# A change to a kernel

A Trainium2 kernel in Tile. Each change is traced through the code before it is run; then its result is given, and at the end why.

## The inputs

From the reference program:

~~~python
D_MODEL = 2048
BATCH = 1
SEQ = 1024
DEPTH = 1
N_META = 16
MIX_WIDTH = D_MODEL
CONV_HEADS = 8
CONV_CH = MIX_WIDTH // 2
CONV_K = 31
POOL_WINDOWS = (2, 4, 8, 16)
POOL_GROUPS = len(POOL_WINDOWS)
POOL_CH = MIX_WIDTH - CONV_CH
POOL_GROUP_CH = POOL_CH // POOL_GROUPS
IN_COLS = 2 * CONV_CH + POOL_CH
N_EXPERT_GROUPS = 4
EXPERTS_PER_GROUP = 8
N_EXPERTS = N_EXPERT_GROUPS * EXPERTS_PER_GROUP
TOP_K = 2
EXPERT_HIDDEN = D_MODEL // 4
EXPERT_BLOCK = 128
DEEPNORM_ALPHA = (2.0 * DEPTH) ** 0.25
DEEPNORM_BETA = (8.0 * DEPTH) ** -0.25
LN_EPS = 1e-5
kernel_name = "hymba_conformer_pool_hmoe_deepnorm"
_first_inputs = setup_inputs
_narrow_inputs = setup_inputs
~~~

The reference program's inputs, by name, type and shape:

~~~text
x: float32 [1, 1024, 2048]
meta_tokens: float32 [16, 2048]
ln_in_g: float32 [2048]
ln_in_b: float32 [2048]
w_in: float32 [1, 2048, 3072]
b_in: float32 [1, 3072]
conv_w: float32 [1, 31, 1, 1024]
conv_b: float32 [1, 1024]
conv_ln_g: float32 [1, 1024]
conv_ln_b: float32 [1, 1024]
pool_w: float32 [1, 4, 256, 256]
pool_b: float32 [1, 4, 256]
pool_scale: float32 [1, 1024]
w_out: float32 [1, 2048, 2048]
b_out: float32 [1, 2048]
ln_mix_g: float32 [1, 2048]
ln_mix_b: float32 [1, 2048]
router_group_w: float32 [1, 2048, 4]
router_group_b: float32 [1, 4]
router_expert_w: float32 [1, 2048, 32]
router_expert_b: float32 [1, 32]
w_gate: float32 [1, 32, 2048, 512]
w_up: float32 [1, 32, 2048, 512]
w_down: float32 [1, 32, 512, 2048]
ln_ffn_g: float32 [1, 2048]
ln_ffn_b: float32 [1, 2048]
~~~

## The kernel

This version passes the check below. Parts that the changes do not touch are left out, as marked.

~~~python
from collections import deque
from contextlib import ExitStack
import numpy as np
import concourse.bass as bass
import concourse.tile as tile
from concourse import mybir
from concourse._compat import with_exitstack
F32 = mybir.dt.float32
F32R = mybir.dt.float32r
BF = mybir.dt.bfloat16
I32 = mybir.dt.int32
U32 = mybir.dt.uint32
AF = mybir.ActivationFunctionType
OP = mybir.AluOpType
AX = mybir.AxisListType
D = 2048
SEQ = 1024
NM = 16
L = SEQ + NM
CC = 1024
TAPS = 31
WINDOWS = (2, 4, 8, 16)
NE = 32
EPG = 8
NG = 4
HID = 512
ALPHA = 2.0 ** 0.25
EPS = 1e-5
P = 128
PIECES = ((0, 256), (256, 528), (528, 1040))
SEGS = (((0, 256, 16),), ((256, 272, 0), (272, 528, 272)), ((528, 1040, 528),))
PTAPS = 8
NT = 14
# ... lines 34 to 40 stand in the diff
POOL_LO = 4
BLOCKS = ([((False, 0, 128), (False, 128, 96)), ((False, 0, 128), (True, 128, 64)), ((False, 0, 128), (True, 128, 32))]
          + [((False, 0, 128),)] * 4 + [((False, 0, 96),)] * 7 + [((True, 0, 64),)] * 5
          + [((True, 0, 48),)] * 3 + [((True, 0, 32),)] * 9)
_BIG = [4, 3, 5, 1, 6, 7, 8, 0, 9, 10, 11, 2, 12, 13]
PERM = [31]
for _i in range(17):
    PERM += [14 + _i] + _BIG[_i:_i + 1]
TGS = ((0, 3), (3, 6), (6, 8))
NONE = 1 << 20
@with_exitstack
def trunk_kernel(ctx, tc, xcat, gin, bin_, grow, brow, w_in, b_in, conv_w, conv_b, cln_g, cln_b,
                 pool_w, pool_b, pool_s, w_out, bo_row, lmg_c, lmb_c, lm_g, lm_b, wr, rb, w_gu, w_dn, lf_g, lf_b,
                 out, dbg=None, stop=None):
    nc = tc.nc
    ctx.enter_context(tc.manual_schedule())
    def fr(ap):
        return ap.bitcast(F32)
    def bc(ap_row, off, n, parts=P):
        return bass.AP(tensor=ap_row.tensor, offset=ap_row.offset + off, ap=[[0, parts], [1, n]])
    cst = ctx.enter_context(tc.tile_pool(name="cst", bufs=1))
    sm = ctx.enter_context(tc.tile_pool(name="sm", bufs=2))
    dr = ctx.enter_context(tc.tile_pool(name="dr", bufs=1, space=bass.MemoryType.DRAM))
    ps = ctx.enter_context(tc.tile_pool(name="ps", bufs=6, space=bass.MemoryType.PSUM))
    def mm():
        return ps.tile([P, 512], F32, name="mm", tag="mm")
    def ms():
        return ps.tile([P, 512], F32, name="ms", tag="ms", bufs=2)
# ... lines 69 to 71 left out
    h1d = dr.tile([SEQ, D], F32, name="h1d")
    tabd = dr.tile([(SEQ + P) * NE, 4], I32, name="tabd")
    yd = dr.tile([2 * SEQ, D], F32, name="yd")
    left = ExitStack()
    stream = left.enter_context(tc.tile_pool(name="stream", bufs=3))
    tp = left.enter_context(tc.tile_pool(name="tp", bufs=NT))
    lp = left.enter_context(tc.tile_pool(name="lp", bufs=3))
    mxs = ExitStack()
    mx = mxs.enter_context(tc.tile_pool(name="mx", bufs=1))
    right = ExitStack()
    hp = right.enter_context(tc.tile_pool(name="hp", bufs=1, side="right"))
    class Background:
        def __init__(self):
            self.q, self.late, self.now, self.credit = deque(), [], 0, 0.0
        def add(self, cost, f, *a):
            self.q.append((cost, f, a))
        def after(self, n, f, *a):
            self.late.append((self.now + n, f, a))
        def tick(self, gain, dt=5.2):
            self.now += dt
            while True:
                x = min(self.late, key=lambda x: x[0], default=None)
                if x is None or x[0] > self.now:
                    break
                self.late.remove(x)
                x[1](*x[2])
            self.credit += gain
            while self.q and self.credit > 0:
                c, f, a = self.q.popleft()
                self.credit -= c
                f(*a)
            if not self.q:
                self.credit = min(self.credit, 0.0)
# ... lines 105 to 108 left out
        def advance(self):
            if self.late:
                x = min(self.late, key=lambda x: x[0])
                self.late.remove(x)
                x[1](*x[2])
            else:
                self.force()
        def flush(self):
            while self.q or self.late:
                self.advance()
    bg = Background()
    topen = {}
    def tt(shape, dt=F32):
        while len(topen) >= NT:
            bg.advance()
# ... lines 124 to 126 left out
    def done(*ts):
        for t in ts:
            topen.pop(id(t))
    def col(src, n, name):
        t = cst.tile([P, n], F32, name=name)
        CL.append((t, src))
# ... lines 133 to 136 left out
    for q in range(3):
        hh.append(hp.tile([P, 4, L], F32R, name=f"hh{q}"))
        hl.append(hp.tile([P, 4, L], F32R, name=f"hl{q}"))
    xs_ = ExitStack()
    xsp = xs_.enter_context(tc.tile_pool(name="xsp", bufs=1, side="right"))
    LQ = deque((i, c) for i in range(3, 9) for c in range(4))
    def ln_load(i, cs=range(4)):
# ... lines 144 to 150 left out
        if i == 0:
            lt = [lp.tile([P, 14 + L], F32, name="l", tag="l") for _ in range(2)]
            XT[i] = [lt[c // 2][:, (c % 2) * 512:(c % 2 + 1) * 512] for c in range(4)]
        for c in cs:
# ... lines 155 to 157 left out
    def ln_pump():
        while LQ and len(topen) < NT:
# ... lines 160 to 164 left out
    jp = cst.tile([P, P], I32, name="jp")
# ... lines 166 to 173 left out
    CL.append((cwt, conv_w))
# ... lines 175 to 183 left out
    def aggr_ops(sts, mean, rs):
# ... lines 185 to 187 left out
        gi = sm.tile([P, m], I32, name=f"gi{m}", tag=f"gi{m}")
        v, var = nc.vector, mv[:, :, 1]
        ops = []
        def add(f, *a, **k):
            ops.append(lambda: f(*a, **k))
        if any(n < P for _, n in sts):
            add(v.memset, mv, 1.0)
        for i, (st, n) in enumerate(sts):
# ... lines 196 to 198 left out
        add(v.tensor_scalar, gi, ve.bitcast(I32), 1, None, op0=OP.arith_shift_right)
        add(v.tensor_scalar, rs.bitcast(I32), gi, -1, 0x5F3759DF, op0=OP.mult, op1=OP.add)
        for _ in range(3):
# ... lines 202 to 213 left out
    def ln_stats(i):
        n = NM if i == 0 else P
        LST[i] = (sm.tile([P, 4, 6], F32, name="st", tag="st", bufs=4), n)
        for c in range(4):
            nc.vector.bn_stats(out=LST[i][0][:n, c, :], in_=XT[i][c][:n])
    def ln_aggr(tiles):
        c0, c1 = CI[tiles[0]], CI[tiles[-1]] + 1
        aggr([LST[i] for i in tiles], xstat[:, 0, c0:c1], xstat[:, 1, c0:c1])
# ... lines 222 to 245 left out
    def ln_evac(tiles, k0, kn, p_):
        w = sum(NM if i == 0 else P for i in tiles)
        c0 = {1: 0, 0: 256}.get(tiles[0], NM + (tiles[0] - 1) * P)
# ... lines 249 to 262 left out
        hv = hh[q][:, kq:kq + kn, c0:c0 + w]
# ... lines 264 to 267 left out
        nc.gpsimd.tensor_tensor(hl[q][:, kq:kq + kn, c0:c0 + w], tv, fr(hv), op=OP.subtract)
        if (k0 + kn) % 4 == 0:
            done(*[XT[i][k0 // 4] for i in tiles if i not in (0, 1, 2)])
    class Stream:
        def __init__(self, srcs, raw_lead, split_lead, lo_engine):
            self.srcs, self.rl, self.sl, self.lo = srcs, raw_lead, split_lead, lo_engine
            self.raws, self.hl = {}, {}
            self.nr = self.ns = 0
            self.pools = (stream,)
        def load(self, last):
            while self.nr <= min(last, len(self.srcs) - 1):
                t = stream.tile([P, 1024], F32, name="raw", tag="raw")
                nc.sync.dma_start(t, self.srcs[self.nr])
                self.raws[self.nr] = t
                self.nr += 1
        def at(self, j, pop=True):
            while self.ns < min(j + self.sl + 1, 2 * len(self.srcs)):
                self.load(self.ns // 2 + self.rl)
                s = self.ns
                src = self.raws[s // 2][:, (s % 2) * 512:(s % 2 + 1) * 512]
# ... lines 288 to 294 left out
            return self.hl.pop(j) if pop else None
    lopen = []
    def ltile():
        while len([x for x in lopen if not x[0]]) >= 3:
            bg.advance()
        lopen.append([False])
# ... lines 301 to 306 left out
    s1 = Stream([w_in[c, h] for c, _ in order for h in range(2)], 2, 2,
# ... lines 308 to 325 left out
    def conv_pool_tap(c, j):
        if j == TAPS - PTAPS:
            VT[c, "pa"] = ltile()
        v, (a, _) = VT[c], VT[c, "pa"]
# ... lines 330 to 333 left out
        for h in range(2):
            t = tt([P, 512])
            nc.scalar.activation(t, v[:, j + h * 512:j + h * 512 + 512], AF.Copy, scale=w)
            bg.after(4.0, conv_pool_add, a[:, h * 512:(h + 1) * 512], t)
# ... lines 338 to 340 left out
    def conv_step(c, s):
# ... lines 342 to 344 left out
        if s == PTAPS - 1:
            VT[c, "open"][0] = True
            bg.after(8.0, conv_join, c)
    def conv_join(c):
        for h in range(2):
            co = tt([P, 512])
            nc.vector.tensor_tensor(co, pend[c][h], VT[c, "pa"][0][:, h * 512:(h + 1) * 512], op=OP.add)
            bg.after(8.0, conv_done, c, h, co)
        VT[c, "pa"][1][0] = True
    def conv_done(c, h, co):
# ... lines 355 to 360 left out
        if c == 7 and h == 1:
            bg.after(9.0, cln_start)
    def a_done(i):
        v, VT[i, "open"] = ltile()
        nc.vector.memset(v[:, :14], 0.0)
        for p_, segs in enumerate(SEGS):
            b0 = PIECES[p_][0]
            for c0, c1, t0 in segs:
                nc.scalar.activation(v[:, 14 + t0:14 + t0 + c1 - c0], PB[i, p_][:, c0 - b0:c1 - b0],
                                     AF.Identity, bias=bin_t[:, i:i + 1])
        VT[i] = v
    def glu(i):
        v = VT[i]
        for p_, (a0, a1) in enumerate(PIECES):
# ... lines 375 to 378 left out
            for c0, c1, t0 in SEGS[p_]:
                vs = v[:, 14 + t0:14 + t0 + c1 - c0]
                nc.vector.tensor_tensor(vs, vs, sg[:, c0 - a0:c1 - a0], op=OP.mult)
# ... lines 382 to 395 left out
    def cln_sq(c, h):
        x_ = cln_load(c, h)
        def s1_():
            nc.vector.tensor_tensor(x_, x_, MB[h], op=OP.subtract)
            bg.after(4.0, s2_)
        def s2_():
# ... lines 402 to 404 left out
            else:
                nc.scalar.activation(x_, x_, AF.Square)
                bg.after(4.0, s3_)
        def s3_():
            nc.gpsimd.tensor_tensor(conv_acc[h], conv_acc[h], x_, op=OP.add)
            done(x_)
            if c == 7:
                bg.after(9.0, cln_rstd, h)
        bg.after(4.0, s1_)
    def cln_rstd(h):
# ... lines 415 to 421 left out
        def part(c):
# ... lines 423 to 429 left out
            if c < 3:
                bg.after(5.0, part, c + 1)
# ... lines 432 to 435 left out
        bg.after(4.0, part, 0)
    def cln_apply(c, h):
        x_ = cln_load(c, h)
        def s1_():
            nc.vector.tensor_tensor(x_, x_, MB[h], op=OP.subtract)
            nc.vector.tensor_tensor(x_, x_, conv_acc[h], op=OP.mult)
            bg.after(4.0, s2_)
        def s2_():
            nc.scalar.activation(x_, x_, AF.Silu, scale=clg[:, c:c + 1], bias=clb[:, c:c + 1])
            bg.after(4.0, s3_)
# ... lines 446 to 449 left out
        bg.after(4.0, s1_)
# ... lines 451 to 458 left out
    def pool_weights(g):
        raw = tt([P, 2, 256])
        nc.sync.dma_start(raw, pool_w[g])
        h_ = tt([P, 2, 256], F32R)
        l_ = tt([P, 2, 256], F32R)
        nc.scalar.activation(h_, raw, AF.Copy)
        nc.vector.tensor_tensor(l_, raw, fr(h_), op=OP.subtract)
        done(raw)
        PW[g] = (h_, l_)
    def u_done(uc):
        u, VT["u", uc, "open"] = ltile()
        for p_, segs in enumerate(SEGS):
            b0 = PIECES[p_][0]
            for c0, c1, t0 in segs:
                nc.scalar.activation(u[:, t0:t0 + c1 - c0], PB[16 + uc, p_][:, c0 - b0:c1 - b0],
# ... lines 474 to 481 left out
    def pool_window(g, kk, h):
# ... lines 483 to 486 left out
        while span < w:
# ... lines 488 to 492 left out
            if src is not u:
# ... lines 494 to 501 left out
        def s2_():
            nc.vector.tensor_tensor(dl, src[:, :512], fr(dh), op=OP.subtract)
            done(src)
            if kk:
                bg.after(6.0, pool_mm, g, 0, h)
                bg.after(9.0, pool_mm, g, 1, h)
        bg.after(4.0, s2_)
        if h:
            VT["u", 2 * g + kk, "open"][0] = True
    def pool_mm(g, e, h):
        wh, wl = PW[g]
        p_ = mm()
        for kk in range(2):
            dh, dl = DT[g, kk, h]
            es = slice(e * P, (e + 1) * P)
# ... lines 517 to 524 left out
        bg.after(4.0, pool_out, c, h, p_)
    def pool_out(c, h, p_):
# ... lines 527 to 532 left out
        bg.after(4.0, store)
# ... lines 534 to 536 left out
    def ln_step(n, g):
# ... lines 538 to 548 left out
        elif f == 2:
# ... lines 550 to 552 left out
        elif f == 4:
            ln_aggr(nx)
        elif f in (5, 6, 7):
# ... lines 556 to 573 left out
    for g in range(8):
        if g % 2 == 0:
            ln_scale((1, 2), g // 2)
        T0.append(ln_turn((1, 2), 2 * g, 2, mm() if g < 6 else ms()))
    s1.at(0, pop=False)
    xs_.close()
    hp3 = right.enter_context(tc.tile_pool(name="hp3", bufs=1, side="right", reuse_waits="tile"))
    hh.append(hp3.tile([P, 4, L], F32R, name="hh3"))
    hl.append(hp3.tile([P, 4, L], F32R, name="hl3"))
# ... lines 583 to 585 left out
    s2 = Stream([w_out[dc, kp] for _ in TGS for dc in range(4) for kp in (0, 1, 2, 3, 7, 6, 5, 4)],
                2, 2, lambda s_: (nc.gpsimd if s_ % 4 == 1 else nc.vector))
    def y_need(k, t1):
        for h in range(2):
            if h * 512 < t1:
                while (k, h) not in ydone:
                    bg.advance()
# ... lines 593 to 601 left out
    for pi, (c, pcs) in enumerate(order):
        for p_ in pcs:
            PB[c, p_] = mm()
        while ln_q and ln_q[0][0] <= (0, 0, 1, 1, 3)[min(pi, 4)]:
            ln_step(*ln_q.popleft())
        for q in range(4):
            wh, wl = s1.at(j)
            for kk in range(4):
                k = 4 * q + kk
                ks = slice(kk * P, (kk + 1) * P)
# ... lines 612 to 621 left out
            if ln_q and (pi > 0 or q > 0) and pi < 4:
                for _ in range(2):
                    if ln_q and ln_q[0][0] <= pi // 2 * 2 + 1:
                        ln_step(*ln_q.popleft())
            if pi + 1 == len(order) and q == 1:
# ... lines 627 to 630 left out
                s2.at(0, pop=False)
            if q < 3:
                bg.tick(5.1 * len(pcs) / 3)
        if pi + 1 == len(order):
            break
        if pcs[-1] == 2:
            if c < 8:
                a_done(c)
            elif c < 16:
                glu(c - 8)
            else:
                u_done(c - 16)
        bg.tick(5.1 * len(pcs) / 3)
    if stop == "p1":
        u_done(UORD[-1])
        bg.flush()
        with ExitStack() as e_:
            b_ = e_.enter_context(tc.tile_pool(name="dbgp", bufs=1))
            for k in range(16):
                for h in range(2):
                    t_ = tt([P, 512])
                    nc.sync.dma_start(t_, ysp[k, :, h * 512:(h + 1) * 512])
                    nc.sync.dma_start(dbg["y"][k, :, h * 512:(h + 1) * 512], t_)
                    done(t_)
        right.close()
        mxs.close()
        left.close()
        return
    nc.vector.tensor_scalar(xars[:, 0], xstat[:, 1, :], ALPHA, None, op0=OP.mult)
    nc.vector.scalar_tensor_tensor(xars[:, 1], xstat[:, 0, :], -1.0, xars[:, 0], op0=OP.mult, op1=OP.mult)
# ... lines 661 to 667 stand in the diff
    ordt = rt.tile([P, 32], I32, name="ordt")
    ovb = rt.tile([P, NOV], I32, name="ovb")
    ove = rt.tile([P, NOV], I32, name="ove")
# ... lines 671 to 681 stand in the diff
            YT[q] = tuple(ya.tile([P, 4, 384], F32R, name=f"y{s_}{q}") for s_ in "hl")
        r = YR.pop((g, k))
        n = r.shape[-1]
        yh, yl = YT[q]
# ... lines 686 to 692 stand in the diff
        nc.sync.dma_start(bp, bass.AP(tensor=browd.tensor, offset=browd.offset + dc * 512,
                                      ap=[[0, P], [1, 512]]))
        for ti in range(*TGS[g]):
            x_ = tt([P, 512])
            nc.sync.dma_start(x_, xcat[NM + ti * P:NM + (ti + 1) * P, dc * 512:(dc + 1) * 512])
            T2[ti] = (x_, gp, bp)
    def resid(ti, step):
        x_, gp, bp = T2[ti]
        if step == 0:
            nc.scalar.activation(x_, x_, AF.Identity, bias=xars[:, 1, CI[1 + ti]:CI[1 + ti] + 1],
                                 scale=xars[:, 0, CI[1 + ti]:CI[1 + ti] + 1])
        elif step == 1:
            nc.vector.tensor_tensor(x_, x_, gp, op=OP.mult)
        else:
# ... lines 707 to 722 stand in the diff
        done(T2[ti][0])
        if (ti < TGS[2][0]) or dc < 3:
            nc.vector.bn_stats(out=ST2[ti][:, dc, :], in_=sl)
            g = next(g for g in range(3) if ti < TGS[g][1])
            bg.after(1.5 + 2.0 * (ti - TGS[g][0]), h1_transpose, g, ti, dc)
    def sml(shape, name, dt=F32):
        n = shape[0]
        t = sm2.tile([P, max(n, 3)] + list(shape[1:]), dt, name=name, tag=name, bufs=1)
        return t[:, :n]
    MS, GM, LG = {}, {}, {}
    READY, ROUTED = [0, 0, 0], [False] * 3
    TR, RT = ms(), ms()
    def mix_stats(g):
        tis = range(*TGS[g])
        n = len(tis)
        m = sml([3, 3], "mst")[:, :, :n]
        aggr([(ST2[ti], P) for ti in tis], m[:, 0], m[:, 1])
        nc.vector.scalar_tensor_tensor(m[:, 2], m[:, 0], -1.0, m[:, 1], op0=OP.mult, op1=OP.mult)
        for i, ti in enumerate(tis):
            MS[ti] = [m[:, r, i:i + 1] for r in range(3)]
        ready(g)
    def mix_load(g, dc):
        a_, b_ = tt([P, 512]), tt([P, 512])
        nc.sync.dma_start(a_, bc(lm_g, dc * 512, 512))
        nc.sync.dma_start(b_, bc(lm_b, dc * 512, 512))
        GM[g, dc] = (a_, b_)
    def mix_affine(g, ti, dc):
        sl = S2[ti][:, dc * 512:(dc + 1) * 512]
        mean, rs, nb = MS[ti]
        gm, bm = GM[g, dc]
        nc.scalar.activation(sl, sl, AF.Identity, bias=nb, scale=rs)
        def s1_():
            nc.vector.tensor_tensor(sl, sl, gm, op=OP.mult)
            bg.after(1.5, s2_)
        def s2_():
            nc.gpsimd.tensor_tensor(sl, sl, bm, op=OP.add)
            if ti + 1 == TGS[g][1]:
                done(gm, bm)
            if dc == 3:
                bg.after(2.0, h1_store, ti)
# ... lines 763 to 769 stand in the diff
            k = 4 * q + kk
            nc.tensor.transpose(p_[:, kk * P:(kk + 1) * P], S2[ti][:, k * P:(k + 1) * P], ident)
        ht = tt([P, 512])
        nc.scalar.activation(ht, p_, AF.Copy)
# ... lines 774 to 780 stand in the diff
        i = ti - TGS[g][0]
        lg = RT[:, i * 40:(i + 1) * 40]
        if g not in LG:
            LG[g] = 0
            n = 40 * (TGS[g][1] - TGS[g][0])
            nc.tensor.matmul(RT[:, :n], zt, zt[:, :n], start=True, stop=False)
        LG[g] += 1
        last = LG[g] == 4 * (TGS[g][1] - TGS[g][0])
        for kk in range(4):
            nc.tensor.matmul(lg, ht[:, kk * P:(kk + 1) * P], wrt[:, 4 * q + kk, :],
                             start=False, stop=last and kk == 3)
        done(ht)
        if last:
            ready(g)
    def ready(g):
        READY[g] += 1
        if READY[g] == 2 and g < 2:
            bg.after(2.5, route, g)
    def route(g):
# ... lines 800 to 806 stand in the diff
        n = len(tis)
        raw = RT[:, :120].rearrange("p (t c) -> p t c", t=3)[:, :n]
        lg = sml([n, 40], "lg")
        for t, ti in enumerate(tis):
            nc.vector.scalar_tensor_tensor(lg[:, t], c12[:, 0], MS[ti][2], c12[:, 1], op0=OP.mult, op1=OP.add)
        for t, ti in enumerate(tis):
            nc.vector.scalar_tensor_tensor(lg[:, t], raw[:, t], MS[ti][1], lg[:, t], op0=OP.mult, op1=OP.add)
        yield
        rk = RT[:, 128:224].rearrange("p (t c) -> p t c", t=3)[:, :n]
        gm, gi, m8, mi = sml([n, 8], "gm"), sml([n, 8], "gi", U32), sml([n, 8], "m8"), sml([n, 8], "mi", U32)
        for t in range(n):
            nc.vector.max(out=gm[:, t], in_=lg[:, t, :8])
            nc.vector.max_index(out=gi[:, t], in_max=gm[:, t], in_values=lg[:, t, :8])
        gf = sml([n, 1], "gf")
        nc.vector.tensor_copy(gf, gi[:, :, 0:1])
        mk = sml([n, NG], "mk")
        nc.vector.tensor_tensor(mk, iot[:, None, :NG].to_broadcast([P, n, NG]), gf.to_broadcast([P, n, NG]),
                                op=OP.is_equal)
        yield
# ... lines 826 to 847 left out
        for t in range(n):
            terms = [(ones_b, oacc)] * (g > 0) + [(ones_b, ob[:, s_]) for s_ in range(t)] + [(tri, ob[:, t])]
            for i, (a_, b_) in enumerate(terms):
# ... lines 851 to 858 left out
        nc.vector.tensor_reduce(out=rr, in_=te.rearrange("p t (k e) -> p t k e", k=2), axis=AX.X, op=OP.add)
        ds_ = sml([n, 2], "ds", I32)
        nc.vector.scalar_tensor_tensor(ds_, rr, float(NE), eid, op0=OP.mult, op1=OP.add)
        rn = sml([n, 4], "rn")
        nc.vector.reciprocal(rn, sn[:, :, :4])
        nc.vector.tensor_tensor(rn, rn, sp[:, :, :4], op=OP.mult)
        den = sml([n, 1], "den")
        nc.vector.tensor_reduce(out=den, in_=rn, axis=AX.X, op=OP.add)
        nc.vector.reciprocal(den, den)
        i0 = tis[0]
        nc.vector.tensor_tensor(ent[:, i0:i0 + n, 0, 2:3].bitcast(F32), sn[:, :, 4:5], den, op=OP.mult)
        nc.vector.tensor_tensor(ent[:, i0:i0 + n, 1, 2:3].bitcast(F32), sp[:, :, 4:5], den, op=OP.mult)
        yield
        for t, ti in enumerate(tis):
            for k in range(2):
                nc.gpsimd.memset(spacer, 0.0)
                SC.append(nc.gpsimd.indirect_dma_start(
                    out=tabd, out_offset=bass.IndirectOffsetOnAxis(ap=ds_[:, t, k:k + 1], axis=0),
                    in_=ent[:, ti, k, :], in_offset=None))
# ... lines 878 to 890 stand in the diff
    zt = rc.tile([1, P], F32, name="zt")
    iot = rc.tile([P, 32], F32, name="iot")
    oacc = rc.tile([P, 32], BF, name="oacc")
    tri = rc.tile([P, P], BF, name="tri")
    ones_b = rc.tile([P, P], BF, name="ones_b")
    ent = rc.tile([P, 8, 2, 4], I32, name="ent")
    def router_setup():
        nc.sync.dma_start(wrt, wr)
        nc.vector.memset(zt, 0.0)
        lgc, lbc, rbt, t2 = (sml([1, n], x)[:, 0] for n, x in ((16, "lgc"), (16, "lbc"), (40, "rbt"), (40, "t2")))
        nc.sync.dma_start(lgc, lmg_c)
        nc.sync.dma_start(lbc, lmb_c)
        nc.sync.dma_start(rbt, bc(rb, 0, 40))
        ones = tt([P, P])
        nc.vector.memset(ones, 1.0)
        def fold(src, dst):
            for h_ in range(2):
                w_ = tt([P, 8, 40])
                ks = slice(8 * h_, 8 * h_ + 8)
                nc.vector.tensor_tensor(w_, wrt[:, ks], src[:, ks, None].to_broadcast([P, 8, 40]), op=OP.mult)
                nc.vector.tensor_reduce(out=t2 if h_ else dst, in_=w_.rearrange("p k e -> p e k"), axis=AX.X, op=OP.add)
                if h_:
                    nc.vector.tensor_tensor(dst, dst, t2, op=OP.add)
                if src is lgc:
                    nc.vector.tensor_copy(wrt[:, ks], w_)
                done(w_)
        def sums():
            cv = c12.rearrange("p a c -> p (a c)")
            nc.tensor.matmul(TR[:, :80], ones, cv, start=True, stop=True)
            nc.vector.tensor_copy(cv, TR[:, :80])
            done(ones)
            nc.vector.tensor_tensor(c12[:, 1], c12[:, 1], rbt, op=OP.add)
            nc.vector.memset(c12[:, 1, 4:8], -1.0e30)
        bg.after(4.0, fold, lbc, c12[:, 1])
        bg.after(8.0, fold, lgc, c12[:, 0])
        bg.after(14.0, sums)
        nc.gpsimd.iota(iot, pattern=[[1, 32]], base=0, channel_multiplier=0,
                       allow_small_or_imprecise_dtypes=True)
        nc.vector.tensor_scalar(tri, jp, 0.0, None, op0=OP.is_gt)
        nc.vector.memset(ones_b, 1.0)
        nc.gpsimd.memset(ent, 0)
        nc.gpsimd.iota(ent[:, :, :, 0], pattern=[[P, 8], [0, 2]], base=0, channel_multiplier=1)
# ... lines 933 to 939 stand in the diff
        done(fill)
    def resid_setup():
        b_, c_ = (sml([1, 16], x)[:, 0] for x in ("ba", "bb"))
        nc.sync.dma_start(b_, brow.rearrange("(p a) -> p a", p=P))
        nc.sync.dma_start(c_, bo_row.rearrange("(p a) -> p a", p=P))
        nc.vector.scalar_tensor_tensor(b_, b_, ALPHA, c_, op0=OP.mult, op1=OP.add)
        nc.sync.dma_start(browd, b_)
    def finish(g):
        bg.add(2.0, mix_stats, g)
        bg.add(0.0, mix_load, g, 0)
        for dc in range(4):
            if dc < 3:
                bg.add(0.0, mix_load, g, dc + 1)
            for ti in range(*TGS[g]):
                bg.add(0.8, mix_affine, g, ti, dc)
    y_split(0, KORD[0])
    y_split(0, KORD[1])
    u_done(UORD[-1])
    j = 0
    for g, (i0, i1) in enumerate(TGS):
        nt = i1 - i0
        for dc in range(4):
            if (g, dc) != (0, 0):
                resid_load(g, dc)
            po = [mm() for _ in range(nt)]
            for n, k in enumerate(KORD):
# ... lines 966 to 972 left out
                        resid_load(g, dc)
                    if n == 6:
                        router_setup()
                wh, wl = s2.at(j)
                j += 1
                yh, yl = YT[k // 4]
                kq = k % 4
                for t_ in range(nt):
                    a_, b_ = yh[:, kq, t_ * P:(t_ + 1) * P], yl[:, kq, t_ * P:(t_ + 1) * P]
                    nc.tensor.matmul(po[t_], a_, wh, start=n == 0, stop=False)
                    nc.tensor.matmul(po[t_], a_, wl, start=False, stop=False)
                    nc.tensor.matmul(po[t_], b_, wh, start=False, stop=n == 15)
                for t_ in range(nt):
                    if n - 6 - t_ in (0, 2, 4):
                        resid(i0 + t_, (n - 6 - t_) // 2)
                if dc == 3 and g < 2:
                    y_load(g + 1, KORD[n])
                    if n >= 3:
# ... lines 991 to 1004 stand in the diff
            finish(g)
    bg.flush()
    ta, tb = range(*TGS[2])
    last_bn = [lambda ti=ti: nc.vector.bn_stats(out=ST2[ti][:, 3, :], in_=S2[ti][:, 1536:]) for ti in (ta, tb)]
    for f in last_bn:
        f()
    HT = []
    for ti in (ta, tb):
        h1_transpose(2, ti, 3, mm())
    mix_stats(2)
    bg.flush()
    r = route_steps(2)
    next(r)
    def last_norm(ti, dc):
        mean, rs, nb = MS[ti]
        sl = S2[ti][:, dc * 512:(dc + 1) * 512]
        nc.scalar.activation(sl, sl, AF.Identity, bias=nb, scale=rs)
    def last_affine(ti, dc, eng):
# ... lines 1023 to 1028 stand in the diff
    for c in chunks[:3]:
        last_affine(*c, nc.gpsimd)
    for _ in r:
# ... lines 1032 to 1047 stand in the diff
        rs3.close()
        left.close()
        return
    rs2.close()
    cps = ms()
    nc.tensor.matmul(cps[:, :32], ones_b, oacc, start=True, stop=False)
    for t in range(2):
        nc.tensor.matmul(cps[:, :32], ones_b, OB[2][:, t], start=False, stop=t == 1)
    left.close()
    moe = ExitStack()
    xgs = ExitStack()
# ... lines 1059 to 1071 stand in the diff
    def eid_of(p):
        if p not in EID:
            if p == 0:
                EID[p] = 0
            else:
                EID[p] = nc.values_load(ordt[0:1, PERM[p]:PERM[p] + 1], engines=SPE, min_val=0, max_val=NE - 1,
                                        skip_runtime_bounds_check_because="five bits")
        return EID[p]
    def wsrc(t, e, u):
# ... lines 1081 to 1088 stand in the diff
        src = t[:, s_ * 1024:(s_ + 1) * 1024]
        h = hlp.tile([P, 1024], F32R, name="eh", tag="eh")
        l = hlp.tile([P, 1024], F32R, name="el", tag="el")
        nc.scalar.activation(h, src, AF.Copy)
        lo.tensor_tensor(l, src, fr(h), op=OP.subtract)
        return h, l
    def ent_load(e, start, n):
        t = enp.tile([P, 4], I32, name="en", tag="en")
        v = tabv[start:start + n] if isinstance(start, int) else tabv[bass.ds(start, n)]
        v = v[:, e] if isinstance(e, int) else v[:, bass.ds(e, 1)].rearrange("r e c -> r (e c)")
        nc.sync.dma_start(t[:n], v)
        return t
    def gather(en, xg, n):
        nc.gpsimd.indirect_dma_start(out=xg[:n], out_offset=None, in_=h1d,
                                     in_offset=bass.IndirectOffsetOnAxis(ap=en[:n, 0:1], axis=0),
                                     bounds_check=SEQ - 1, oob_is_err=False)
    def scatter(en, xg, n):
        nc.gpsimd.indirect_dma_start(out=yd, out_offset=bass.IndirectOffsetOnAxis(ap=en[:n, 1:2], axis=0),
                                     in_=xg[:n], in_offset=None, bounds_check=2 * SEQ - 1, oob_is_err=False)
# ... lines 1108 to 1139 left out
    class Block:
# ... lines 1141 to 1143 left out
        def x_alloc(self):
            self.xt = [xtp.tile([P, 16, P], F32R, name="xt", tag="xt") for _ in range(1 if self.packed else 2)]
        def x_quad(self, q):
            p_ = ms()
            m, nk = self.m, 512 // self.m
            for kk in range(nk):
                k = nk * q + kk
                nc.tensor.transpose(p_[:, kk * m:(kk + 1) * m], self.xg[:m, k * P:(k + 1) * P], ident[:m, :m])
            pv = p_.rearrange("p (k n) -> p k n", k=nk)
            ks = slice(nk * q, nk * q + nk)
# ... lines 1154 to 1157 left out
        def gu(self, k, wh, wl):
            a_, st, sp_ = self.xt[0][:, k, :], k == 0, k == 15
            for i in range(2):
                ws = slice(i * 512, (i + 1) * 512)
# ... lines 1162 to 1167 left out
        def hidden(self):
# ... lines 1169 to 1189 left out
            self.ht = [hbp.tile([P, 512], F32R, name=f"ht{s_}", tag=f"ht{s_}") for s_ in "hl"]
            hth, htl = (t[:, :4 * m] for t in self.ht)
            nc.scalar.activation(hth, p_[:, :4 * m], AF.Copy)
            nc.vector.tensor_tensor(htl, p_[:, :4 * m], fr(hth), op=OP.subtract)
        def down(self, pd, half, wh, wl):
            m = self.m
            for i in range(2):
                k = 2 * half + i
                ks, ws = slice(k * m, (k + 1) * m), slice(i * 512, (i + 1) * 512)
                nc.tensor.matmul(pd[:m], self.ht[0][:, ks], wh[:, ws], start=k == 0, stop=False)
                nc.tensor.matmul(pd[:m], self.ht[0][:, ks], wl[:, ws], start=False, stop=False)
                nc.tensor.matmul(pd[:m], self.ht[1][:, ks], wh[:, ws], start=False, stop=k == 3)
        def y_out(self, pd, dc):
# ... lines 1203 to 1205 left out
            xs = self.xg[:m, dc * 512:(dc + 1) * 512]
            nc.vector.scalar_tensor_tensor(xs, xs, ALPHA / 2, t[:m], op0=OP.mult, op1=OP.add)
    POS = [[Block(*b) for b in (((False, 0, P),) if p == 0 else BLOCKS[PERM[p]])] for p in range(NE)]
    ALL = [(p, b) for p in range(NE) for b in POS[p]]
    FIN = [(len(ALL) - 1 - d) % NXG for d in (4, 3)]
    for m, (p, b) in enumerate(ALL):
        b.xg = XG[m % NXG]
    next_ent, next_gather = [0], [0]
    def ents(upto):
        while next_ent[0] < min(upto, len(ALL)):
            p, b = ALL[next_ent[0]]
            b.en = ent_load(eid_of(p), b.start, b.m)
            next_ent[0] += 1
    def gathers(upto):
        while next_gather[0] < min(upto, len(ALL)):
            b = ALL[next_gather[0]][1]
            gather(b.en, b.xg, b.n)
            next_gather[0] += 1
    def tiles_of(p):
        return sum(1 if b.packed else 2 for b in POS[p])
    def ahead(p):
        if p < 1 or p + 1 >= NE or len(POS[p]) + len(POS[p + 1]) > 2:
            return 0
        return LOOK if p + 2 < NE else 16
    steps = []
    for p in range(NE):
        steps += [("G", p, k) for k in range(ahead(p - 1), 16)]
        steps += [("G", p + 1, k) for k in range(ahead(p))]
        steps += [("D", p, k) for k in range(8)]
    units = []
# ... lines 1236 to 1266 stand in the diff
    nc.vector.tensor_copy(cnt, cps[:, :32])
    nc.vector.scalar_tensor_tensor(key, cnt, 32.0, kio, op0=OP.mult, op1=OP.add)
    nc.vector.memset(key[:, 0:1], -1.0)
    nc.vector.tensor_copy(kw, key)
    for r in range(4):
        nc.vector.max(out=sk[:, 8 * r:8 * r + 8], in_=kw)
        if r < 3:
# ... lines 1274 to 1292 stand in the diff
    def x_next():
        b, q = todo.popleft()
        if q == 0:
            b.x_alloc()
        b.x_quad(q)
    def quads(p):
        return [(b, q) for b in POS[p] for q in range(2 if b.packed else 4)]
# ... lines 1300 to 1305 stand in the diff
                for b in POS[p]:
                    b.gb = PB6[2 * (ngb[0] % 2):][:2]
                    ngb[0] += 1
                ents(ndone[0] + NXG + 4)
            if k == min(ahead(p - 1), LOOK) + 2 and x_early(p):
                todo.extend(quads(p + 1))
            for b in POS[p]:
                b.gu(k, wh, wl)
            if k == 15:
                while todo:
                    x_next()
                chain.extend((p, b.hidden()) for b in POS[p])
                if p + 1 < NE and not x_early(p):
                    todo.extend(quads(p + 1))
        else:
            if k == 0:
                live = [c for c in chain if c[0] == p]
                while live:
                    live = [c for c in live if next(c[1], 0) is None]
                while chain and chain[0][0] == p:
# ... lines 1326 to 1335 left out
            if k == 7:
                gathers(ndone[0] + NXG)
                ndone[0] += len(POS[p])
                for b in POS[p]:
                    scatter(b.en, b.xg, b.n)
        if chain and k != 15 and next(chain[0][1], 0) is not None:
            chain.popleft()
        if todo and (kind == "D" or k % 2):
            x_next()
        while todo and kind == "D" and k == 7:
            x_next()
        if n > 40:
            next(rest, 0)
        if (kind, p, k) == ("D", NE - 2, 0):
            nc.sync.dma_start(XG[FIN[0]], bc(lf_g, 0, D))
            nc.sync.dma_start(XG[FIN[1]], bc(lf_b, 0, D))
    for _ in rest:
        pass
    nov = nc.values_load(novt[0:1, 0:1], min_val=0, max_val=NOV,
                         skip_runtime_bounds_check_because="2048 assignments leave out at most 48 blocks")
    with tc.For_i(0, nov, 1) as it:
        e = nc.values_load(ove[0:1, bass.ds(it, 1)], engines=SPE, min_val=0, max_val=NE - 1,
                           skip_runtime_bounds_check_because="five bits")
        st = nc.values_load(ovb[0:1, bass.ds(it, 1)], engines=SPE, min_val=0, max_val=SEQ,
                            skip_runtime_bounds_check_because="a start lies below the expert's row count")
        blk = Block(False, st, P)
        blk.en, blk.xg, blk.gb = ent_load(e, st, P), XG[(len(ALL) - 1) % NXG], PB6[:2]
        gather(blk.en, blk.xg, P)
        blk.x_alloc()
# ... lines 1365 to 1378 stand in the diff
            blk.y_out(PB6[2 + dc], dc)
        scatter(blk.en, blk.xg, P)
    moe.close()
    rs3.close()
    fin = ExitStack()
    yp = fin.enter_context(tc.tile_pool(name="yp", bufs=8, reuse_waits="tile"))
    fs = fin.enter_context(tc.tile_pool(name="fs", bufs=4, reuse_waits="tile"))
    fg, fb = XG[FIN[0]], XG[FIN[1]]
    yv = yd.rearrange("(t k) d -> t k d", k=2)
    Y = {}
    for i in range(8):
        for hf in range(2):
            Y[i, hf] = yp.tile([P, 2, D // 2], F32, name="yy", tag=f"yy{hf}")
            nc.sync.dma_start(Y[i, hf], yv[i * P:(i + 1) * P, :, hf * (D // 2):(hf + 1) * (D // 2)])
    def piece(i, c):
        return Y[i, c // 2][:, :, (c % 2) * 512:(c % 2 + 1) * 512]
    def y_sum(i):
        for c in range(4):
            y = piece(i, c)
            (nc.vector if i < 2 and c % 2 else nc.gpsimd).tensor_tensor(y[:, 0], y[:, 0], y[:, 1], op=OP.add)
    RS = {}
    def stat_ops(i):
# ... lines 1401 to 1404 left out
        ops.append(lambda: nc.vector.scalar_tensor_tensor(rs[:, 2:3], rs[:, 0:1], -1.0, rs[:, 1:2],
                                                          op0=OP.mult, op1=OP.mult))
        return ops
    def out_ops(i):
# ... lines 1409 to 1412 left out
        for c in range(4):
            s_, cs = piece(i, c)[:, 0], slice(c * 512, (c + 1) * 512)
            eng = nc.vector if c % 2 or i == 7 else nc.gpsimd
            def mul(s_=s_, cs=cs):
                nc.vector.tensor_tensor(s_, s_, fg[:, cs], op=OP.mult)
            def add(s_=s_, cs=cs, eng=eng, c=c):
                eng.tensor_tensor(s_, s_, fb[:, cs], op=OP.add)
# ... lines 1420 to 1428 left out
    for i in range(8):
# ... lines 1430 to 1432 left out
        while a_ or b_:
            if b_:
                b_.pop(0)()
            if a_ and (len(a_) > len(b_) // 2 or not b_):
                a_.pop(0)()
    fin.close()
    xgs.close()
_OUT = ((1, SEQ, D), "float32")
def pack(i):
# ... lines 1442 to 1451 left out
    z = np.zeros((D, 4), np.float32)
# ... lines 1453 to 1473 left out
def kernel(**inputs):
# ... lines 1475 to 1479 left out
    for name in _ORDER:
        a = packed[name]
        arrays[f"in_{name}_dram"] = a
        args.append(nc.dram_tensor(f"in_{name}_dram", a.shape, mybir.dt.from_np(a.dtype),
                                   kind="ExternalInput").ap())
    args.append(nc.dram_tensor("out_0_dram", _OUT[0], F32, kind="ExternalOutput").ap())
# ... lines 1486 to 1489 left out
~~~

## The check

Each version is built for the chip and then run in the instruction-level simulator with its race detector on. The run must end, and the outputs must be finite and agree with the reference within bounds. A version can fail by a data race, a semaphore race, a deadlock, NaN or inf, wrong values, a read of memory that it has not written, or a refusal by the build. The simulator fills memory that was never written with NaN and refuses most reads of bytes that still belong to an earlier tile. Tile gives a tile its slot at its first write; tiles of one tag take their slots in the order in which the code first writes them, while other ready work may be reordered; a deadlock over slots is found when the kernel is built.

## Change 1, to the kernel above

~~~diff
--- before.py
+++ after.py
@@ -34,7 +34,8 @@
 LDVE = (3,)
 CI = (2, 0, 1, 3, 4, 5, 6, 7, 8)
 NRAW = 10
-NRB = 3
+NER = 8
+NRB = 6
 NXG = 5
 NOV = 48
 LOOK = 4
@@ -661,7 +662,6 @@
     right.close()
     mxs.close()
     ya = left.enter_context(tc.tile_pool(name="ya", bufs=1, reuse_waits="tile"))
-    bigp = left.enter_context(tc.tile_pool(name="bigp", bufs=4, reuse_waits="tile"))
     rs2, rs3 = ExitStack(), ExitStack()
     raws0 = {}
     rt = rs3.enter_context(tc.tile_pool(name="rt", bufs=1, side="right", reuse_waits="tile"))
@@ -671,11 +671,13 @@
     cnt, key, sk, eio = (rt.tile([P, 32], F32, name=n_) for n_ in ("cnt", "key", "sk", "eio"))
     nc.gpsimd.iota(eio, pattern=[[1, 32]], base=1, channel_multiplier=0, allow_small_or_imprecise_dtypes=True)
     novt = rt.tile([P, 1], I32, name="novt")
-    rbp = rs3.enter_context(tc.tile_pool(name="rbp", bufs=NRB, side="right", reuse_waits="tile"))
+    erp = rs3.enter_context(tc.tile_pool(name="erp", bufs=NER, side="right", reuse_waits="tile"))
     st2 = rs2.enter_context(tc.tile_pool(name="st2", bufs=3, side="right", reuse_waits="tile"))
     s2.pools, s2.sl = (stream, st2), 5
     rc = left.enter_context(tc.tile_pool(name="rc", bufs=1, reuse_waits="tile"))
     sm2 = left.enter_context(tc.tile_pool(name="sm2", bufs=2, reuse_waits="tile"))
+    def er_tile():
+        return erp.tile([P, 2048], F32, name="er", tag="er")
     def y_split(g, k):
         q, kq = divmod(k, 4)
         if q not in YT:
@@ -686,7 +688,8 @@
         nc.scalar.activation(yh[:, kq, :n], r, AF.Copy)
         nc.vector.tensor_tensor(yl[:, kq, :n], r, fr(yh[:, kq, :n]), op=OP.subtract)
         done(r)
-    T2, S2, ST2 = {}, {}, {}
+    T2, ST2 = {}, {}
+    S2 = [er_tile() for _ in range(8)]
     def resid_load(g, dc):
         gp, bp = tt([P, 512]), tt([P, 512])
         nc.sync.dma_start(gp, bc(grow, dc * 512, 512))
@@ -707,16 +710,9 @@
             nc.gpsimd.tensor_tensor(x_, x_, bp, op=OP.add)
             if ti + 1 in (3, 6, 8):
                 done(gp, bp)
-    BIGOPEN, BO = [], {}
-    def big_slot(ti):
-        while len([x for x in BIGOPEN if not x[0]]) >= 4:
-            bg.advance()
-        BIGOPEN.append([False])
-        BO[ti] = BIGOPEN[-1]
-        return bigp.tile([P, D], F32, name="big", tag="big")
+    STORED = [False] * 8
     def out_piece(ti, dc, p_):
         if dc == 0:
-            S2[ti] = big_slot(ti)
             ST2[ti] = sm2.tile([P, 4, 6], F32, name="st2", tag="st2", bufs=6)
         sl = S2[ti][:, dc * 512:(dc + 1) * 512]
         nc.vector.tensor_tensor(sl, p_, T2[ti][0], op=OP.add)
@@ -763,7 +759,7 @@
         bg.after(1.5, s1_)
     def h1_store(ti):
         nc.scalar.dma_start(h1d[ti * P:(ti + 1) * P, :], S2[ti])
-        BO[ti][0] = True
+        STORED[ti] = True
     def h1_transpose(g, ti, q, p_=None):
         p_ = TR if p_ is None else p_
         for kk in range(4):
@@ -774,7 +770,7 @@
         bg.after(2.0, router_mm, g, ti, q, ht)
     def router_mm(g, ti, q, ht):
         if g and not ROUTED[g - 1]:
-            bg.after(2.0, router_mm, g, ti, q, ht)
+            HELD.append((g, ti, q, ht))
             return
         router_prod(g, ti, q, ht)
     def router_prod(g, ti, q, ht):
@@ -800,7 +796,7 @@
         r = route_steps(g)
         def go():
             if next(r, 0) is None:
-                bg.after(2.5, go)
+                bg.after(2.5 if g == 0 else 4.0, go)
         go()
     def route_steps(g):
         tis = list(range(*TGS[g]))
@@ -878,13 +874,16 @@
                 for o_ in SC[:-1]:
                     tc.declare_no_dep(SC[-1].ins, o_.ins, reason="rows of other assignments")
         ROUTED[g] = True
+        for i, h_ in enumerate(HELD):
+            bg.after(2.0 * i + 1.0, router_prod, *h_)
+        HELD.clear()
         OB[g] = ob
         for t in range(n if g < 2 else 0):
             if tis[t]:
                 nc.vector.tensor_tensor(oacc, oacc, ob[:, t], op=OP.add)
             else:
                 nc.vector.tensor_copy(oacc, ob[:, t])
-    SC, OB = [], {}
+    SC, OB, HELD = [], {}, []
     spacer = rc.tile([1, 1], F32, name="spacer")
     wrt = rc.tile([P, 16, 40], F32, name="wrt")
     c12 = rc.tile([P, 2, 40], F32, name="c12")
@@ -933,7 +932,7 @@
         nc.gpsimd.iota(ent[:, :, :, 1], pattern=[[2 * P, 8], [1, 2]], base=0, channel_multiplier=2)
         fill = tt([P, 96, 4], I32)
         nc.gpsimd.memset(fill, 0)
-        nc.gpsimd.memset(fill[:, :, 1], NONE)
+        nc.gpsimd.memset(fill[:, :, :2], NONE)
         for k in range(3):
             nc.sync.dma_start(tabd.rearrange("(p a) c -> p (a c)", p=P)[:, k * 384:(k + 1) * 384],
                               fill.rearrange("p a c -> p (a c)"))
@@ -991,14 +990,14 @@
                         y_split(g + 1, KORD[n - 3])
                 if g and dc == 0 and n < 3:
                     y_split(g, KORD[13 + n])
-                if g == 2 and n % 8 == 7 and len(raws0) < NRB:
+                if n % 8 == 5 and len(raws0) < NRB and STORED[len(raws0)]:
                     u = len(raws0)
-                    raws0[u] = rbp.tile([P, 2048], F32, name="er", tag="er")
+                    raws0[u] = er_tile()
                     nc.sync.dma_start(raws0[u], w_gu[0, u])
                 if (g, dc, n) == (2, 3, 12):
                     for d_ in range(4):
                         mix_load(2, d_)
-                bg.tick(1.2 * nt / 3, 0.65 * nt)
+                bg.tick((1.2, 1.0, 0.48)[g] * nt / 3, 0.65 * nt)
             for t_ in range(nt):
                 out_piece(i0 + t_, dc, po[t_])
         if g < 2:
@@ -1023,6 +1022,9 @@
         sl = S2[ti][:, dc * 512:(dc + 1) * 512]
         eng.tensor_tensor(sl, sl, GM[2, dc][0], op=OP.mult)
         eng.tensor_tensor(sl, sl, GM[2, dc][1], op=OP.add)
+    def h1_part(ti, c0, c1):
+        cs = slice(c0 * 512, c1 * 512)
+        nc.scalar.dma_start(h1d[ti * P:(ti + 1) * P, cs], S2[ti][:, cs])
     chunks = [(tb, 0), (tb, 1), (tb, 2), (ta, 0), (ta, 1), (ta, 2), (ta, 3), (tb, 3)]
     for c in chunks:
         last_norm(*c)
@@ -1032,16 +1034,20 @@
         pass
     for c in chunks[3:]:
         last_affine(*c, nc.vector)
-        if c[1] == 3:
-            h1_store(c[0])
+        if c == (ta, 1):
+            h1_part(tb, 0, 3)
+        if c == (ta, 2):
+            h1_part(ta, 0, 2)
+    h1_part(ta, 2, 4)
+    h1_part(tb, 3, 4)
     for dc in range(4):
         done(*GM[2, dc])
     if stop == "p2":
         for ti in range(8):
-            t_ = bigp.tile([P, D], F32, name="big", tag="big")
+            t_ = er_tile()
             nc.sync.dma_start(t_, h1d[ti * P:(ti + 1) * P, :])
             nc.sync.dma_start(dbg["h1"][ti * P:(ti + 1) * P, :], t_)
-        t_ = bigp.tile([P, 1024], I32, name="big", tag="big")
+        t_ = er_tile()[:, :1024].bitcast(I32)
         nc.sync.dma_start(t_, tabd[:SEQ * NE].rearrange("(p a) c -> p (a c)", p=P))
         nc.sync.dma_start(dbg["tab"].rearrange("(p a) c -> p (a c)", p=P), t_)
         rs2.close()
@@ -1059,13 +1065,13 @@
     xgp = xgs.enter_context(tc.tile_pool(name="xgp", bufs=1, reuse_waits="tile"))
     pool = lambda n_, b_: moe.enter_context(tc.tile_pool(name=n_, bufs=b_, reuse_waits="tile"))
     hbp = pool("hbp", 2)
-    rap = pool("rap", NRAW - NRB)
+    rap = pool("rap", NRAW - NER)
+    hlp = pool("hlp", 4)
     xtp = pool("xtp", 4)
-    hlp = pool("hlp", 4)
     enp = pool("enp", 11)
     ovp = pool("ovp", 1)
     tabv = tabd.rearrange("(r e) c -> r e c", e=NE)
-    XG = [xgp.tile([P, D], F32, name=f"xg{i}") for i in range(NXG)]
+    XG = {i: xgp.tile([P, D], F32, name=f"xg{i}") for i in (3, 4, 0, 1, 2)}
     PB6 = [mm() for _ in range(6)]
     EID = {}
     SPE = [mybir.EngineType.SP]
@@ -1081,8 +1087,10 @@
         if isinstance(e, int):
             return t[e, u]
         return t[bass.ds(e, 1), u].rearrange("a p n -> (a p) n")
-    def raw_load(n, e, u):
-        t = (rbp if n % NRAW < NRB else rap).tile([P, 2048], F32, name="er", tag="er")
+    def rap_tile():
+        return rap.tile([P, 2048], F32, name="er", tag="er")
+    def raw_load(slot, e, u):
+        t = slot()
         nc.sync.dma_start(t, wsrc(w_gu, e, u) if u < 8 else wsrc(w_dn, e, u - 8))
         return t
     def split(t, s_, lo):
@@ -1236,31 +1244,41 @@
     for kind, p, k in steps[::2]:
         units.append((p, k // 2 + (8 if kind == "D" else 0)))
     raws, hls = {}, {}
+    slots = []
     nsplit = [0]
+    def load_next(slot):
+        u = len(slots)
+        p, uu = units[u]
+        raws[u] = raw_load(slot, eid_of(p), uu)
+        slots.append(slot)
     def feed(s_):
         while nsplit[0] <= min(s_, len(steps) - 1):
             n = nsplit[0]
             u, half = divmod(n, 2)
-            hls[n] = split(raws[u], half, nc.gpsimd if n % POOL_LO == 1 else nc.vector)
+            hls[n] = split(raws[u], half, nc.gpsimd if n % POOL_LO == 1 and n > 3 else nc.vector)
             if half:
                 raws.pop(u)
-                if u + NRAW < len(units):
-                    p, uu = units[u + NRAW]
-                    raws[u + NRAW] = raw_load(u + NRAW, eid_of(p), uu)
+                if slots[u] is not None and len(slots) < len(units):
+                    load_next(slots[u])
             nsplit[0] += 1
     def x_early(p):
         if p + 1 == NE or tiles_of(p) + tiles_of(p + 1) > 4:
             return []
         return [(b, q) for b in POS[p + 1] for q in range(2 if b.packed else 4)]
-    def first_load(u):
-        p, uu = units[u]
-        raws[u] = raws0.pop(u) if u in raws0 else raw_load(u, eid_of(p), uu)
-    n0 = next((u for u in range(NRAW) if units[u][0]), NRAW)
-    for u in range(n0):
-        first_load(u)
+    for u in range(12):
+        if u in raws0:
+            raws[u] = raws0.pop(u)
+            slots.append(er_tile)
+        elif u < NRB:
+            load_next(er_tile)
+    for _ in range(NRAW - NER):
+        load_next(rap_tile)
+    for m in (3, 4):
+        load_next(lambda m=m: XG[m])
+        slots[-1] = None
+    nc.gpsimd.memset(XG[0], 0.0)
     ents(1)
     gathers(1)
-    feed(3)
     kio = ovp.tile([P, 32], F32, name="kio")
     nc.gpsimd.iota(kio, pattern=[[-1, 32]], base=31, channel_multiplier=0, allow_small_or_imprecise_dtypes=True)
     kw = ovp.tile([P, 32], F32, name="kw")
@@ -1274,19 +1292,19 @@
             nc.vector.match_replace(out=kw, in_to_replace=sk[:, 8 * r:8 * r + 8], in_values=kw, imm_value=-2.0)
     nc.vector.tensor_copy(ordt, sk)
     nc.vector.tensor_scalar(ordt, ordt, 31, 31, op0=OP.bitwise_and, op1=OP.bitwise_xor)
-    for u in range(n0, NRAW):
-        first_load(u)
     ents(NXG)
+    for _ in range(NER - NRB):
+        load_next(er_tile)
+    feed(3)
     for b in POS[0]:
         b.x_alloc()
         for q in range(4):
             b.x_quad(q)
-    for m in range(1, NXG):
-        if ALL[m][1].n < P:
-            nc.gpsimd.memset(XG[m][64:], 0.0)
-            if ALL[m][1].n < 64:
-                nc.gpsimd.memset(XG[m][:64], 0.0)
-    gathers(NXG)
+    def first_rows(ms_):
+        for m in ms_:
+            nc.gpsimd.memset(XG[m], 0.0)
+            gathers(m + 1)
+    first_rows((1, 2))
     chain = deque()
     todo = deque()
     npd, ngb, ndone = [0], [0], [0]
@@ -1300,6 +1318,8 @@
     rest = overflow_list()
     for n, (kind, p, k) in enumerate(steps):
         feed(n + 3)
+        if n == 17:
+            first_rows((3, 4))
         wh, wl = hls.pop(n)
         if kind == "G":
             if k == 0:
@@ -1365,14 +1385,14 @@
         for q in range(4):
             blk.x_quad(q)
         for u in range(8):
-            t = raw_load(u, e, u)
+            t = raw_load(er_tile, e, u)
             for half in range(2):
                 wh, wl = split(t, half, nc.vector)
                 blk.gu(2 * u + half, wh, wl)
         for _ in blk.hidden():
             pass
         for dc in range(4):
-            t = raw_load(8 + dc, e, 8 + dc)
+            t = raw_load(er_tile, e, 8 + dc)
             for half in range(2):
                 wh, wl = split(t, half, nc.vector)
                 blk.down(PB6[2 + dc], half, wh, wl)
~~~

### Trace

1. The diff in order.
- Constants: `NER = 8`; `NRB` goes from 3 to 6.
- `bigp` (4 x 8 KiB) and `rbp` (3 x 8 KiB) become `erp` (8 x 8 KiB, right side, tag "er").
- `S2` becomes eight `er_tile()` handles; `big_slot` and its wait go; `STORED` replaces `BO`.
- `router_mm` parks in `HELD`; `route` steps every 4.0 for g > 0; `HELD` is emptied after `ROUTED[g] = True`.
- The filler rows of `tabd` get `NONE` in columns 0 and 1.
- Prefetch into `raws0` is gated by `STORED`; the tick gains change.
- `h1_part` stores the last two rows in four parts.
- `rap` shrinks to 2, `hlp` moves before `xtp`, `XG` becomes a dict.
- `raw_load` takes a slot function; `slots` drives reloads; XG[3] and XG[4] hold units 8 and 9.
- XG memsets cover whole tiles; `first_rows((3, 4))` runs at n == 17; the overflow loop uses `er_tile`.

2. Slots of "er" in the mixing phase. S2[0..2] are first written at the end of g=0 dc=0, S2[3..5] at g=1 dc=0, S2[6..7] at g=2 dc=0. A prefetch runs at n = 5 and 13, under `STORED[len(raws0)]`. Can a prefetch before S2[6] starve it? In g=1 only STORED[0..2] can be set, so r prefetches mean r finished rows. Live tiles before S2[6] are 6 - stored + r, at most 6; two more make 8. Afterwards 8 - stored + r stays at most 8. In order terms, with r = 3, S2[6] is tile 9 and follows tile 1, which is stored. The handles take no slot until written, so `S2 = [er_tile() for _ in range(8)]` reserves nothing in a wrong order. This closes.

3. Does `STORED[ti]` come after every access of S2[ti]? `h1_store` follows `mix_affine` of dc 3. The last transpose reader is queued at 1.5 + 2.0*(ti - first), at most 5.5. For g=0 the dc 3 affine needs 2 + 9*0.8 = 9.2 credits at 1.0 per tick, and each tick advances `now` by 1.95. Nine ticks pass 17 units, well after 5.5. For g=1 the gain is 0.32 per tick with dt 1.3, slower still in credit. `advance` takes late work before queue work. The transposes precede the affine that overwrites their data.

4. `HELD`. Does a parked product get lost, or run into the shared `RT` early? The g=1 products wait for ROUTED[0] and the g=2 ones for ROUTED[1]. The flag is set at the end of `route_steps`, and the same passage schedules `bg.after(2.0 * i + 1.0, router_prod, *h_)`, arguments bound at once. `bg.flush()` does not look at HELD, but pending `go` entries are in `late`, so route(1) ends inside the flush and adds the held work there. Order among products is free: the first one per g issues the zero matmul with `start=True`, and the eighth or twelfth is `last`.

Is `tt` able to stick with 14 open tiles? At (2,3,12) there may be 6 held `ht`, 8 `mix_load` tiles and 2 `x_`, 16 in all. `advance` then runs route(1), which frees the `ht` tiles through late entries. Route needs READY[1] == 2, whose work is in `late` or `q`. The held entries no longer spin in `late`. Their name exists: `SC, OB, HELD = [], {}, []` runs before the first call.

5. Space in the mixing phase. `erp` is 65536 bytes against 24576 + 32768 = 57344 before, a growth of 8192. The cst, sm and sm2 declarations and the stream tiles are partly left out, so the total cannot be formed. In the expert phase `erp` 8 plus `rap` 2 is ten tiles, as 3 plus 7 was.

6. `h1_part`. Chunks are (tb,0..2) on gpsimd, then (ta,0), (ta,1), (ta,2), (ta,3), (tb,3) on vector. After (ta,1), tb columns 0 to 1535 are stored; after (ta,2), ta 0 to 1023; after the loop, ta 1024 to 2047 and tb 1536 to 2047. Every column is covered once, after its affine. The Trainium skill says DMAs on one queue are not ordered, but each store writes other bytes of `h1d`, and the gathers read `h1d` through a tracked tile.

7. Unit bookkeeping. `ahead(0)` is 0, so p=0 gives 24 steps and 12 units, all expert 0. The first loop leaves `slots` with 6 entries, because raws0 is a prefix. Two `rap` tiles are units 6 and 7, XG[3] and XG[4] are 8 and 9, and the last two `er_tile` are 10 and 11. In `feed`, u=0 loads unit 12, u=7 loads 19, u=8 and 9 load none, u=10 loads 20, and u=12 reuses slots[12] = slots[0]. Unit u+10 is therefore always loaded before its split. `eid_of(1)` reads `ordt`; `ents(NXG)` and `feed(3)` both stand after `ordt` is computed.

8. Slots for units 10 and 11: do they need a unit still waiting? Units 0 to 5 hold six; S2[6] and S2[7] have had their last accesses emitted in step 6. Eight slots suffice. If rotation instead made unit 10 follow unit 0, unit 0's split waits for its own load and for work written before unit 10's load, but not for unit 10's load, so no cycle arises on that count either. In the loop each freed er unit is followed by one er request, and each freed rap unit by one rap request.

9. XG[3] and XG[4] as weights, then rows. At n=17, `feed(20)` has split steps 16 to 19, which are units 8 and 9, before `first_rows((3, 4))` memsets and gathers. The five first blocks belong to p = 0 to 4, and p=3 is transposed during p=2, later than n=17. `[P, D]` F32 has the 2048 columns that `raw_load` writes. `lambda m=m` binds each index. At n=23 `gathers(ndone[0] + NXG)` asks for 5, already issued.

10. Filler index `NONE` in the gather. `bounds_check=SEQ - 1, oob_is_err=False` skips such rows, so the destination keeps its old bytes. Who wrote them? XG[0] has `nc.gpsimd.memset(XG[0], 0.0)` before `gathers(1)`; XG[1..4] are memset in `first_rows`, in full, before their gather. Later blocks find stale finite rows; the fill sets columns 2 and 3 to 0, and the scatter skips column 1 `NONE`. A skipped row never reaches `yd`. `fill[:, :, :2]` is a legal strided I32 memset on GpSimd in SBUF.

11. The overflow loop takes 12 `er_tile` in turn from 8 slots, each split before the next requests; all earlier units are consumed by then. `n > 3` only moves step 1's low part to vector.

12. Forecast. No fault follows from the printed lines. The riskiest access is the gather that now skips filler rows, closed by the whole-tile memsets of XG[0..4]; next is XG[3] used as a weight slot, closed by `feed(n + 3)` before n == 17. What stays open is the 8 KiB growth of step 5. The version is expected to pass.

Verdict before the run: it passes the check (chance of passing: 77 in 100).

### Result

The version passed the check.

## Why change 1 passed

A near version read memory that it had not written, or went out of bounds:

~~~text
RuntimeError: Attempt to read data for sbuf tensor ordt_6279 (id: 675) accessed memory that's potentially conflicting with
  - hl2_94 (line 140, id: 11)
~~~

From that version to this one:

~~~diff
--- before.py
+++ after.py
@@ -933,5 +933,5 @@
         fill = tt([P, 96, 4], I32)
         nc.gpsimd.memset(fill, 0)
-        nc.gpsimd.memset(fill[:, :, 1], NONE)
+        nc.gpsimd.memset(fill[:, :, :2], NONE)
         for k in range(3):
             nc.sync.dma_start(tabd.rearrange("(p a) c -> p (a c)", p=P)[:, k * 384:(k + 1) * 384],
@@ -1256,5 +1256,5 @@
             n = nsplit[0]
             u, half = divmod(n, 2)
-            hls[n] = split(raws[u], half, nc.gpsimd if n % POOL_LO == 1 else nc.vector)
+            hls[n] = split(raws[u], half, nc.gpsimd if n % POOL_LO == 1 and n > 3 else nc.vector)
             if half:
                 raws.pop(u)
@@ -1277,9 +1277,7 @@
         load_next(lambda m=m: XG[m])
         slots[-1] = None
+    nc.gpsimd.memset(XG[0], 0.0)
     ents(1)
     gathers(1)
-    for _ in range(NER - NRB):
-        load_next(er_tile)
-    feed(3)
     kio = ovp.tile([P, 32], F32, name="kio")
     nc.gpsimd.iota(kio, pattern=[[-1, 32]], base=31, channel_multiplier=0, allow_small_or_imprecise_dtypes=True)
@@ -1296,4 +1294,7 @@
     nc.vector.tensor_scalar(ordt, ordt, 31, 31, op0=OP.bitwise_and, op1=OP.bitwise_xor)
     ents(NXG)
+    for _ in range(NER - NRB):
+        load_next(er_tile)
+    feed(3)
     for b in POS[0]:
         b.x_alloc()
@@ -1302,8 +1303,5 @@
     def first_rows(ms_):
         for m in ms_:
-            if ALL[m][1].n < P:
-                nc.gpsimd.memset(XG[m][64:], 0.0)
-                if ALL[m][1].n < 64:
-                    nc.gpsimd.memset(XG[m][:64], 0.0)
+            nc.gpsimd.memset(XG[m], 0.0)
             gathers(m + 1)
     first_rows((1, 2))
~~~

The easiest place to break is the first reload inside `feed(3)`. `ahead(0)` is 0, so p = 0 has 24 steps, and units 0 to 11 all belong to expert 0. Twelve units are loaded first (six, two in `rap`, two in `XG[3]` and `XG[4]`, two in `er`), so when `feed(3)` finishes units 0 and 1, `load_next(slots[u])` asks for units 12 and 13. Their p is 1, and `eid_of(1)` reads `ordt` through `nc.values_load(ordt[0:1, ...])`. Here `nc.vector.tensor_copy(ordt, sk)` and the line after it come before `ents(NXG)`, which here makes that read first and keeps the value in `EID`, and before `feed(3)`, so the read follows the write.

The near version ran the two `er` loads and `feed(3)` right after `gathers(1)`, before `ordt` was written and before `ents(NXG)`. Its message names exactly `ordt`, whose bytes were still `hl2`'s. The rule comes from the message and the stated check: a tile gets its slot at its first write, and most reads of bytes that still belong to an earlier tile are refused.

The kernel before the change also called `feed(3)` early. What protected it was `u + NRAW`: it reloaded units 10 and 11, still expert 0, and `eid_of(0)` is the constant 0.

On a chip. No chip run of this version is shown, and a pass in the simulator leaves that open.

The trace in hindsight. The forecast was right. Step 7 decided it: 12 units of expert 0, `u=0 loads unit 12`, `eid_of(1)` reads `ordt`, and "`feed(3)` both stand after `ordt` is computed"; all of this recounts. It did not say that the two reloads inside `feed(3)`, if run before `ents(NXG)`, would be the first to need the second expert's number, and step 12 ranked the filler gather as riskiest instead. The pass settles the 8192 bytes left open in step 5. Step 4's account of `advance` with 16 tiles wanted leans partly on the left-out `force`, and the pass shows only that nothing stuck.

To carry over. When a change deepens a prefetch (here from 10 units to 12), recount which expert the first reloads ask for, and check that the table giving that expert's number is written before the call that issues them.
